# A change to a kernel

A Trainium2 kernel in Tile. Each change is traced through the code before it is run; then its result is given, and at the end why.

## The inputs

From the reference program:

~~~python
D_MODEL = 1024
BATCH = 1
SEQ = 512
DEPTH = 1
DEC_BATCH = 1
DEC_SEQ = 64
PAST_LEN = 1024
CHUNK = 64
EPS = 1e-6
D_FF = 4096
SSD_HEADS = 16
SSD_HEAD_DIM = 64
SSD_WIDTH = SSD_HEADS * SSD_HEAD_DIM
SSD_GROUPS = 4
SSD_STATE = 128
SSD_CONV = 4
SSD_CONV_DIM = SSD_WIDTH + 2 * SSD_GROUPS * SSD_STATE
ATT_HEADS = 8
ATT_HEAD_DIM = 64
ATT_WIDTH = ATT_HEADS * ATT_HEAD_DIM
ATT_LEFT_CHUNKS = 8
ATT_PAST = ATT_LEFT_CHUNKS * CHUNK
REL_CLIP = 128
MLSTM_HEADS = 4
MLSTM_HEAD_DIM = 128
MLSTM_WIDTH = MLSTM_HEADS * MLSTM_HEAD_DIM
IN_SIZES = (SSD_WIDTH, SSD_CONV_DIM, SSD_HEADS,
            ATT_WIDTH, ATT_WIDTH, ATT_WIDTH,
            MLSTM_WIDTH, MLSTM_WIDTH, MLSTM_WIDTH, MLSTM_WIDTH, MLSTM_HEADS, MLSTM_HEADS,
            3 * D_MODEL)
IN_DIM = sum(IN_SIZES)
kernel_name = "hybrid_streaming_ssd_band_mlstm_step"
~~~

The reference program's inputs, by name, type and shape:

~~~text
x_prompt: float32 [1, 512, 1024]
x_sample: float32 [1, 64, 1024]
cache_attn_k: float32 [1, 1, 512, 8, 64]
cache_attn_v: float32 [1, 1, 512, 8, 64]
state_ssd: float32 [1, 1, 16, 64, 128]
state_ssd_conv: float32 [1, 1, 3, 2048]
state_mlstm_c: float32 [1, 1, 4, 128, 128]
state_mlstm_n: float32 [1, 1, 4, 128]
state_mlstm_m: float32 [1, 1, 4]
norm_ffn1: float32 [1, 1024]
w_ffn1_in: float32 [1, 1024, 8192]
w_ffn1_out: float32 [1, 4096, 1024]
norm_mix: float32 [1, 1024]
w_in: float32 [1, 1024, 9752]
ssd_conv_w: float32 [1, 4, 2048]
ssd_conv_b: float32 [1, 2048]
ssd_dt_bias: float32 [1, 16]
ssd_a_log: float32 [1, 16]
ssd_d: float32 [1, 16]
ssd_norm: float32 [1, 1024]
attn_rel_bias: float32 [1, 257, 8]
mlstm_gate_bias: float32 [1, 8]
mlstm_norm: float32 [1, 512]
w_proj_ssd: float32 [1, 1024, 1024]
w_proj_attn: float32 [1, 512, 1024]
w_proj_mlstm: float32 [1, 512, 1024]
w_out: float32 [1, 1024, 1024]
norm_ffn2: float32 [1, 1024]
w_ffn2_in: float32 [1, 1024, 8192]
w_ffn2_out: float32 [1, 4096, 1024]
final_norm: float32 [1024]
~~~

## The kernel

This version passes the check below. Parts that the changes do not touch are left out, as marked.

~~~python
from collections import deque
from contextlib import ExitStack, contextmanager, nullcontext
from functools import partial
import numpy as np
import concourse.bass as bass
import concourse.tile as tile
from concourse import mybir
from concourse.masks import make_identity
F32 = mybir.dt.float32
F32R = mybir.dt.float32r
AF = mybir.ActivationFunctionType
ALU = mybir.AluOpType
AX = mybir.AxisListType
T = 576
TP = 512
HALVES = ((0, 256), (256, 320))
CH = [(0, 128), (128, 128), (256, 128), (384, 128), (512, 64)]
NB = 63
NS = 115
FH = 288
NPLAIN = 4
BUFS = {"g": 9, "t": 5, "P": 4, "Q": 2, "bias": 2}
FBUFS = {"P": 5, "g": 5, "s": 3}
WBUFS = {"wr": 5, "wx": 4, "wy": 2, "ph": 6, "pl": 6}
PBUFS = {"s": 2, "x": 2, "v": 1}
NWARM = 14
AHEAD = 5
EVAC = 300
NGATES = {10: 0, 11: 4}
STAY = (8, 9, 10, 11)
ORDER = [(c[0], int(c[1])) for c in "a0 a1 m0 s0 a2 a3 s1 m1 s2 m2 s3 m3".split()]
TC = {"schedule_with_timeline_sim": True}
C_G1, C_GM, C_GS, C_G2, C_GF = 0, 8, 16, 24, 32
C_D = 40
C_CW = 48
C_CB = 112
C_ML = 128
C_GB = 132
C_AL = 183
C_M0 = 134
C_CS = 135
C_N = 203
O_Z, O_X, O_B, O_C, O_DT = 0, 1024, 2048, 2560, 3072
O_AQ, O_AK, O_AV = 3088, 3600, 4112
O_MQ, O_MK, O_MV, O_MO, O_MI, O_MF = 4624, 5136, 5648, 6160, 6672, 6676
O_GS, O_GA, O_GM = 6680, 7704, 8728
class Rows(list):
    def __getitem__(self, at):
        p, k, t = at
        return super().__getitem__(k)[p, t]
class Hybrid:
    def __init__(self, ctx, tc, I, O):
        self.tc, self.nc, self.I, self.O = tc, tc.nc, I, O
        self.op = None
        self.stay = {}
        self.plan = []
        self.splan = []
        self.ahead = {}
        self.pin = {}
        self.b_i = 0
        self.behind = 0
        self.jobs, self.gap, self.side = deque(), 0, iter(())
        nc = self.nc
        self.const = ctx.enter_context(tc.tile_pool(name="const", bufs=1))
        self.dram = ctx.enter_context(tc.tile_pool(name="scr", bufs=1, space=bass.MemoryType.DRAM))
        c = self.const
        self.R1 = c.tile([128, 8, T], F32, name="R1")
        self.rs = c.tile([128, T], F32, name="rs")
        self.small = ctx.enter_context(tc.tile_pool(name="small", bufs=8, reuse_waits="tile"))
        self.wt = ctx.enter_context(tc.tile_pool(name="wt", bufs=1, reuse_waits="tile"))
        self.xs = self.dram.tile([128, 8, T], F32, name="xs")
        self.ys = [self.dram.tile([128, T], F32, name=f"ys{i}") for i in range(16)]
        self.gs = [self.dram.tile([128, T], F32, name=f"gs{i}") for i in range(24)]
        self.scr = self.dram.tile([24, T], F32, name="scr_rows")
    @contextmanager
    def pools(self, name, **which):
        with ExitStack() as s:
            for n, kw in which.items():
                kw = kw or {}
                setattr(self, n, s.enter_context(self.tc.tile_pool(name=name + n, bufs=1, reuse_waits="tile", **kw)))
            yield
    PS = dict(space=bass.MemoryType.PSUM)
    def operand_tiles(self, pool):
        TG, ops = {}, {}
        for group in ((self.T_X1,), (self.T_X4,), (self.T_X3, self.T_A11), (self.T_A22,), (self.T_A21, self.T_X2)):
            n = len(group)
            hl = [pool.tile([128, n, 4, FH], F32R, name=f"T{p}{n}{group[0]}") for p in "HL"]
            TG[group[0]] = hl
            for i, t in enumerate(group):
                ops[t] = [v[:, i, :, :] for v in hl]
        return TG, ops
    def pair_of(self, pool, shape, names):
        return [pool.tile(shape, F32R, name=n) for n in names]
    @contextmanager
    def ffn_phase(self, name):
        with self.wide(name), self.pools(name, tp=None, wp=None):
            self.mixer = False
            self.TG, self.T = self.operand_tiles(self.tp)
            self.hidden = ExitStack()
            self.hidden_tiles(name)
            yield
            self.hidden.close()
    @contextmanager
    def wide(self, name):
        with self.pools(name, acc=self.PS, psp=self.PS):
            self.pbufs = {"x": 2}
            self.banks, self.bank_i = 6, 0
            yield
    def hidden_tiles(self, name):
        self.hidden.close()
        self.hidden.enter_context(self.pools(name, yp=dict(side="right"), qp=dict(side="right")))
        self.sqp = self.qp, {"na": 1, "sq": 2}
        self.YH, self.YL = self.pair_of(self.yp, [128, 8, T], ("YH", "YL"))
    def t(self, tag, shape=(128, T)):
        pool = self.gp if tag == "g" else self.fp
        return pool.tile(list(shape), F32, name=tag, tag=tag, bufs=BUFS[tag])
    def P(self, shape=(128, T)):
        pool, bufs = (self.fp, BUFS["P"]) if self.mixer else (self.wp, FBUFS["P"])
        return pool.tile(list(shape), F32, name="P", tag="P", bufs=bufs)
    def Q(self, shape=(128, 5, 128)):
        return self.fp.tile(list(shape), F32, name="Q", tag="Q", bufs=BUFS["Q"])
    def unit(self, shape, tag, bufs):
        return self.fp.tile(list(shape), F32, name=tag, tag=tag, bufs=bufs)
    def b(self, step, r0):
        i = 2 + self.b_i % 2 * 3
        self.b_i += 1
        self.nc.scalar.dma_start(self.R1[:, i:i + 2, :], self.rows(r0, 128, step))
        return [self.R1[:, i + j, :] for j in range(3)]
    def bank(self):
        i = self.bank_i % self.banks
        self.bank_i += 1
        return self.acc.tile([128, 512], F32, name="acc", tag=f"acc{i}", bufs=1)
    def half_bank(self, i):
        return self.acc.tile([128, 512], F32, name="acc", tag=f"acc{i}", bufs=1)[:, :FH]
    def ps(self, tag):
        return self.psp.tile([128, 512], F32, name="ps_" + tag, tag=tag, bufs=self.pbufs[tag])
    def squares(self, tag):
        pool, bufs = self.sqp
        if pool is self.op:
            return self.op.tile([128, T], F32, name=bufs[tag], tag=bufs[tag], bufs=2)[:, :320]
        return pool.tile([128, 320], F32, name=tag, tag=tag, bufs=bufs[tag])
    def sm(self):
        return self.small.tile([128, 8], F32, name="sm", tag="sm")
    def setup(self):
        nc, c = self.nc, self.const
        self.cst = c.tile([128, C_N], F32, name="cst")
        self.ones = c.tile([128, 128], F32, name="ones")
        nc.gpsimd.memset(self.ones, 1.0)
        self.mhalf = c.tile([128, 1], F32, name="mhalf")
        nc.gpsimd.memset(self.mhalf, -0.5)
        nc.gpsimd.tensor_tensor(self.sm()[:, 0:2], self.ones[:, 0:2], self.mhalf.broadcast_to([128, 2]), op=ALU.pow)
        warm = self.ps("x")
        for _ in range(NWARM):
            nc.tensor.matmul(warm[:, :128], self.ones, self.ones, start=True, stop=True)
        self.ident = c.tile([128, 128], F32, name="ident")
        make_identity(nc, self.ident)
        self.mask = c.tile([128, 128], F32, name="mask")
        nc.gpsimd.affine_select(out=self.mask, in_=self.ones, compare_op=ALU.is_ge, fill=0.0,
                                base=0, pattern=[[1, 128]], channel_multiplier=-1)
        self.zero = c.tile([128, 3], F32, name="zero")
        nc.gpsimd.memset(self.zero, 0.0)
    def weights(self, desc):
        if desc in self.ahead:
            return self.ahead.pop(desc)
        i = len(self.plan)
        self.plan.append(desc)
        return [self.weight_half(i, c) for c in (0, 512)]
    def weight_half(self, i, c):
        w = self.ring("wr")
        self.wload = self.nc.sync.dma_start(w, self.I["wblk"][i][:, c:c + 512]).ins
        return self.parts(w)
    def ring(self, tag, dt=F32, shape=(128, 512)):
        pool = self.gp if tag == "wy" else self.wt
        return pool.tile(list(shape), dt, name=tag, tag=tag, bufs=WBUFS[tag])
    def parts(self, src):
        return self.split(src, self.ring("ph", F32R), self.ring("pl", F32R))
    def col(self, name, n0):
        return (name, 0, 1024, n0, 128), [(0, 128, 8)]
    def matmuls(self, ps, h, parts, c0, step, nk, xh, xl, k0, ks=None):
        nc = self.nc
        a, n = HALVES[h]
        for k in ks or range(nk):
            o = k * step + c0
            hi, lo = parts[o // 512]
            wsl = slice(o % 512, o % 512 + 128)
            for i, (wt, xx) in enumerate(((hi, xh), (hi, xl), (lo, xh))):
                nc.tensor.matmul(ps[:, :n], wt[:, wsl], xx[:, k0 + k, a:a + n],
                                 start=(k == 0 and i == 0), stop=(k == nk - 1 and i == 2))
    def gemm(self, tiles, xh, xl, k0=0, half_major=False, order=(0, 1), beside=0):
        if half_major:
            wt = {}
            for h in order:
                if h == order[0] and beside:
                    a, n = HALVES[h]
                    made = []
                    for desc, outs in tiles[:beside]:
                        wt[desc] = self.weights(desc)
                        made.append((wt[desc], self.bank(), outs[0][1]))
                    for k in range(8):
                        for parts, ps, _ in made:
                            self.matmuls(ps, h, parts, 0, 128, 8, xh, xl, k0, (k,))
                    for _, ps, evac in made:
                        evac(h, ps[:, :n], slice(a, a + n))
                for desc, outs in tiles[beside if h == order[0] else 0:]:
                    if desc not in wt:
                        wt[desc] = self.weights(desc)
                    for c0, evac in outs:
                        a, n = HALVES[h]
                        ps = self.bank()
                        with (self.tc.issue_after(self.pin.pop(desc)) if desc in self.pin else nullcontext()):
                            self.matmuls(ps, h, wt[desc], c0, desc[4], desc[2] // 128, xh, xl, k0)
                        evac(h, ps[:, :n], slice(a, a + n))
            return
        for desc, outs in tiles:
            wt = self.weights(desc)
            for c0, evac in outs:
                for h in range(2):
                    a, n = HALVES[h]
                    ps = self.bank()
                    self.matmuls(ps, h, wt, c0, desc[4], desc[2] // 128, xh, xl, k0)
                    evac(h, ps[:, :n], slice(a, a + n))
    def split(self, src, hi, lo):
        self.cast = self.nc.scalar.copy(hi, src).ins
        self.nc.vector.tensor_tensor(lo, src, hi.bitcast(F32), op=ALU.subtract)
        return hi, lo
    def sumsq(self, x, k, h, acc, first=None):
        nc = self.nc
        a, n = HALVES[h]
        if first is True or first is None and k == 0:
            nc.scalar.activation(acc[:, :n], x[:, k, a:a + n], AF.Square)
            return
        sq = self.squares("sq")
        nc.scalar.activation(sq[:, :n], x[:, k, a:a + n], AF.Square)
        nc.vector.tensor_tensor(acc[:, :n], acc[:, :n], sq[:, :n], op=ALU.add)
    def rsqrt(self, r, src, m, scale, eps=1e-6):
        nc = self.nc
        first = nc.vector.tensor_scalar(r[:, :m], src, scale, eps, op0=ALU.mult, op1=ALU.add)
        second = nc.gpsimd.tensor_tensor(r[:, :m], r[:, :m], self.mhalf.broadcast_to([128, m]), op=ALU.pow)
        return first.ins, second.ins
    def total(self, sqs, n, pt):
        for c in range((n + 127) // 128):
            L = min(128, n - c * 128)
            for i, sq in enumerate(sqs):
                last = self.nc.tensor.matmul(pt[:L, c:c + 1], sq[:, c * 128:c * 128 + L], self.ones[:, 0:1],
                                             start=(i == 0), stop=(i == len(sqs) - 1))
        return last.ins
    def spread(self, pt, n):
        nc = self.nc
        r = self.sm()
        m = n // 128
        first = self.rsqrt(r, pt[:, :m], m, 1.0 / 1024)
        if n % 128:
            nc.vector.tensor_scalar(r[:64, m:m + 1], pt[:64, m:m + 1], 1.0 / 1024, 1e-6, op0=ALU.mult, op1=ALU.add)
            nc.gpsimd.tensor_tensor(r[:64, m:m + 1], r[:64, m:m + 1], self.mhalf[:64], op=ALU.pow)
        ps = self.ps("x")
        for c in range((n + 127) // 128):
            L = min(128, n - c * 128)
            nc.tensor.matmul(ps[:, c * 128:c * 128 + L], r[:L, c:c + 1].broadcast_to([L, 128]), self.ident[:L, :L],
                             start=True, stop=True)
        return ps, first
    def scaled(self, x, g0, hi, lo, k, sl, tile=False):
        nc = self.nc
        g = self.cst[:, g0 + k:g0 + k + 1]
        x = x if tile else x[:, k, sl]
        first = nc.scalar.activation(hi[:, k, sl], x, AF.Copy, scale=g)
        nc.vector.scalar_tensor_tensor(lo[:, k, sl], x, g, hi[:, k, sl].bitcast(F32),
                                       op0=ALU.mult, op1=ALU.subtract)
        return first.ins
    def norm(self, x, g0, hi, lo):
        nc = self.nc
        with self.tc.high_priority(offset=1500):
            for h, (a, n) in enumerate(HALVES):
                sl = slice(a, a + n)
                acc = self.squares("na")
                for k in range(8):
                    self.scaled(x, g0, hi, lo, k, sl)
                    self.sumsq(x, k, h, acc)
                pt = self.ps("x")
                self.total([acc], n, pt)
                nc.scalar.copy(self.rs[:, sl], self.spread(pt, n)[0][:, :n])
    def norm_first(self, x, g0, hi, lo, pin):
        nc, tc = self.nc, self.tc
        after = []
        for h, (a, n) in enumerate(HALVES):
            sl = slice(a, a + n)
            sq = self.s0.tile([128, 8, n], F32, name="sq0", tag=f"sq{h}")
            pt = self.ps("x")
            with ExitStack() as order:
                for i in after:
                    order.enter_context(tc.issue_after(i))
                with (nullcontext() if h else tc.issue_after(self.cast_first[0])):
                    for k in range(8):
                        scaled = self.scaled(x, g0, hi, lo, k, sl)
                if h == 0:
                    order.enter_context(tc.issue_after(scaled))
                    order.enter_context(tc.issue_after(self.cast_first[1]))
                for k in range(8):
                    nc.scalar.activation(sq[:, k, :], x[:, k, sl], AF.Square)
                    if k:
                        nc.vector.tensor_tensor(sq[:, 0, :], sq[:, 0, :], sq[:, k, :], op=ALU.add)
                with tc.high_priority(offset=1500):
                    last = self.total([sq[:, 0, :]], n, pt)
                    if h == 0:
                        self.pin[pin] = last
                    ps, after = self.spread(pt, n)
                    nc.scalar.copy(self.rs[:, sl], ps[:, :n])
    def norm_out(self, x, g0, out):
        nc = self.nc
        with self.tc.high_priority(offset=1500):
            for h in (1, 0):
                a, n = HALVES[h]
                sl = slice(a, a + n)
                acc = self.squares("na")
                pt = self.ps("x")
                for k in range(8):
                    if h == 0 and k == 7:
                        sq = self.squares("sq")
                        nc.scalar.activation(sq[:, :n], x[:, k, sl], AF.Square)
                        self.total([acc, sq], n, pt)
                    else:
                        self.sumsq(x, k, h, acc)
                    nc.scalar.activation(x[:, k, sl], x[:, k, sl], AF.Copy, scale=self.cst[:, g0 + k:g0 + k + 1])
                if h:
                    self.total([acc], n, pt)
                    ps, _ = self.spread(pt, n)
                    rb = self.rs[:, :320]
                    nc.scalar.copy(rb, ps[:, :n])
                else:
                    r = self.sm()
                    self.rsqrt(r, pt[:, :2], 2, 1.0 / 1024)
        tr = [self.bank() for _ in range(4)]
        for k in range(8):
            for c in range(2):
                nc.tensor.transpose(tr[2 * c + k // 4][:, (k % 4) * 128:(k % 4 + 1) * 128],
                                    x[:, k, c * 128:(c + 1) * 128], self.ident)
        for i in range(4):
            o = self.ring("wr")
            if i % 2:
                nc.vector.tensor_scalar(o, tr[i], r[:, i // 2:i // 2 + 1], None, op0=ALU.mult)
            else:
                nc.scalar.activation(o, tr[i], AF.Copy, scale=r[:, i // 2:i // 2 + 1])
            eng = nc.sync if i % 2 else nc.scalar
            eng.dma_start(out[0][i // 2 * 128:(i // 2 + 1) * 128, i % 2 * 512:(i % 2 + 1) * 512], o)
        a, n = HALVES[1]
        sl = slice(a, a + n)
        for k in range(8):
            eng = nc.gpsimd if k % 2 else nc.vector
            eng.tensor_tensor(x[:, k, sl], x[:, k, sl], rb, op=ALU.mult)
            if k % 4 == 3:
                nc.sync.dma_start(out[1].rearrange("(k p) t -> p k t", p=128)[:, k - 3:k + 1, :], x[:, k - 3:k + 1, sl])
    def operands(self, x, g0, kk):
        nc = self.nc
        put = lambda src, t: self.split(src, *(v[:, :, kk, :] for v in self.TG[t]))
        buf = lambda tag: self.op.tile([128, 2, FH], F32, name=tag, tag=tag, bufs=2)
        b1, b2 = buf("xk"), buf("xk")
        for xk, k in ((b1, kk), (b2, kk + 4)):
            nc.vector.scalar_tensor_tensor(xk.rearrange("p h t -> p (h t)"), x[:, k, :],
                                           self.cst[:, g0 + k:g0 + k + 1], self.rs, op0=ALU.mult, op1=ALU.mult)
        put(b1[:, 0:1, :], self.T_X4)
        put(b2[:, 1:2, :], self.T_X1)
        d1 = buf("xd")
        nc.vector.tensor_tensor(d1, b1, b2[:, 1:2, :].broadcast_to([128, 2, FH]), op=ALU.subtract)
        put(d1, self.T_X3)
        d2 = buf("xd")
        nc.vector.tensor_tensor(d2[:, 0, :], b1[:, 1, :], b1[:, 0, :], op=ALU.subtract)
        nc.vector.tensor_tensor(d2[:, 1, :], b2[:, 0, :], b1[:, 0, :], op=ALU.subtract)
        put(d2, self.T_A21)
        d3 = buf("xd")[:, 0:1, :]
        nc.vector.tensor_tensor(d3, b2[:, 1:2, :], b2[:, 0:1, :], op=ALU.subtract)
        put(d3, self.T_A22)
    T_X3, T_A11, T_A21, T_X2, T_A22, T_X4, T_X1 = range(7)
    def fetch_sums(self, desc):
        nc = self.nc
        i = len(self.splan)
# ... lines 375 to 384 left out
        def add():
            with self.tc.issue_after(self.sums_after):
                nc.gpsimd.dma_start(x12, src[:, 1:3, :], accum_op=ALU.add)
        return {"x12": x12, "src": src}, add
    def fetch(self, raw):
        for q in (2, 3, 0) if self.mixer else (0, 2, 3):
            raw[q] = self.ring("wr")
            self.nc.sync.dma_start(raw[q], raw["src"][:, q, :])
    def operand(self, raw, t):
        x12 = raw["x12"]
        add = lambda o, one, two: self.nc.gpsimd.tensor_tensor(o, one, two, op=ALU.add)
# ... lines 396 to 405 left out
        return self.parts({self.T_X1: x12[:, 0, :], self.T_X2: x12[:, 1, :], self.T_X3: x3, self.T_X4: x4,
                           self.T_A11: raw[0], self.T_A22: raw[2], self.T_A21: raw[3]}[t])
    def stream(self, seq, order, banks):
        uses = [(n - d, t) for n in range(len(seq) + 1) for d, t in order if 0 <= n - d < len(seq)]
        raw, ops, st, begin = {}, {}, {}, {}
        def make(n, t):
            for m in range(n, min(n + 3, len(seq))):
                if m not in raw:
                    raw[m], begin[m] = self.fetch_sums(seq[m][0])
                if m in begin and (m < n + 2 or t == self.T_X3):
                    begin.pop(m)()
                if m < n + 2 and 0 not in raw[m]:
                    self.fetch(raw[m])
            ops[n, t] = self.operand(raw[n], t)
# ... lines 420 to 433 left out
    def pairs(self, seq):
        nc = self.nc
        order = ((0, self.T_X1), (0, self.T_A11), (1, self.T_A22), (0, self.T_X4), (0, self.T_X3), (1, self.T_X2),
                 (0, self.T_A21))
        H = (slice(0, FH), slice(FH, T))
        def tmp(ps, scale):
            o = self.gp.tile([128, FH], F32, name="uv", tag="uv", bufs=4)
            with self.tc.high_priority(offset=EVAC):
                nc.scalar.activation(o, ps, AF.Copy, scale=scale)
            return o
        def emit(ps, scale, other=None, op=None):
            def go(dst, a=0, b=FH, func=None):
                with self.tc.high_priority(offset=EVAC):
                    if other is None:
                        nc.scalar.activation(dst, ps[:, a:b], func or AF.Copy, scale=scale)
                        return
                    nc.vector.scalar_tensor_tensor(dst, ps[:, a:b], scale, other[:, a:b], op0=ALU.mult, op1=op)
                if func:
                    nc.scalar.activation(dst, dst, func)
            return go
# ... lines 454 to 475 left out
    def tick(self):
        next(self.side, None)
        if self.gap:
            self.gap -= 1
        while not self.gap and self.jobs:
            gap = next(self.jobs[0], None)
            if gap is None:
                self.jobs.popleft()
            else:
                self.gap = gap
    def drain(self):
        for _ in self.side:
            pass
        for job in self.jobs:
            for _ in job:
                pass
        self.jobs.clear()
    def plain(self, tiles, half_major=False):
        def evac(scale, put):
            def go(h, ps, sl):
                def emit(dst, a=0, b=None, func=None):
                    b = ps.shape[1] if b is None else b
                    self.nc.vector.scalar_tensor_tensor(dst, ps[:, a:b], scale, self.rs[:, sl.start + a:sl.start + b],
                                                        op0=ALU.mult, op1=ALU.mult)
                    if func:
                        self.nc.scalar.activation(dst, dst, func)
                put(h, sl, emit)
            return go
        self.gemm([((name, 0, 1024, c, 128), [(0, evac(scale, put))]) for (name, c), scale, put in tiles],
                  self.XH, self.XL, half_major=half_major)
    def product(self, ps, ops, moving, start):
        self.tick()
        hi, lo = ops
        th, tl = moving
        for kk in range(4):
            wsl = slice(kk * 128, (kk + 1) * 128)
            for i, (wt, xx) in enumerate(((hi, th), (hi, tl), (lo, th))):
                self.nc.tensor.matmul(ps, wt[:, wsl], xx[:, kk, :], start=(start and kk == 0 and i == 0),
                                      stop=(kk == 3 and i == 2), skip_group_check=True)
    def swiglu(self, done):
        nc = self.nc
        s = {}
        def on(t, ps):
            if t == self.T_X1:
                s["g"] = self.wp.tile([128, 2, FH], F32, name="g", tag="g", bufs=FBUFS["g"])
# ... lines 521 to 539 left out
    def residual(self, x, m, done):
        parts = {self.T_X1: (0, 1, 0.5), self.T_A11: (0, 1, 0.5), self.T_X3: (1, 1, -0.5), self.T_X4: (1, 0, 0.5),
                 self.T_A22: (1, 0, -0.5), self.T_A21: (1, 1, 0.5), self.T_X2: (0, 0, 0.5)}
        def on(t, ps):
            e, h, scale = parts[t]
            o = x[:, 2 * m + e, h * FH:(h + 1) * FH]
            self.nc.vector.scalar_tensor_tensor(o, ps, scale, o, op0=ALU.mult, op1=ALU.add)
            if t == self.T_X2 and done:
                done()
        return on
# ... lines 550 to 567 left out
    def hidden_parts(self, slot, g):
        self.split(g.rearrange("p h t -> p (h t)"), self.YH[:, slot, :], self.YL[:, slot, :])
        yield 1
    def ffn(self, x, g0, win, wout, name, last=(0, 1)):
        nc = self.nc
        rs = self.rs
        def evac_a(box):
            def go(h, ps, sl):
                s = self.op.tile([128, 320], F32, name="s", tag="s", bufs=FBUFS["s"])
                n = ps.shape[1]
                nc.vector.tensor_tensor(s[:, :n], ps, rs[:, sl], op=ALU.mult)
                nc.scalar.activation(s[:, :n], s[:, :n], AF.Silu)
                turn = nc.gpsimd.tensor_tensor(s[:, :n], s[:, :n], rs[:, sl], op=ALU.mult)
                if box is boxes[1]:
                    self.sums_after = turn.ins
                box[h] = s
            return go
        def evac_b(box):
            def go(h, ps, sl):
                n = ps.shape[1]
                if h == 0:
                    box["g"] = self.wp.tile([128, 2, FH], F32, name="g", tag="g", bufs=FBUFS["g"])
                g = box["g"].rearrange("p h t -> p (h t)")
                nc.vector.tensor_tensor(g[:, sl], ps, box[h][:, :n], op=ALU.mult)
            return go
        def evac_o(ot):
            def go(h, ps, sl):
                nc.vector.scalar_tensor_tensor(x[:, ot, sl], ps, 0.5, x[:, ot, sl], op0=ALU.mult, op1=ALU.add)
            return go
        def at(c, j):
            return (8 * c + (j if c == 3 else j % 2 * 4 + j // 2)) * 128
        boxes = [{} for _ in range(NPLAIN)]
        tiles = []
        for j, box in enumerate(boxes):
            tiles.append(((win, 0, 1024, at(0, j), 128), [(0, evac_a(box))]))
            tiles.append(((win, 0, 1024, 4096 + at(0, j), 128), [(0, evac_b(box))]))
        with self.pools(name, op=None):
            self.gemm(tiles[:3], self.YH, self.YL, half_major=True, beside=2 if name == "a" else 0)
            for k in range(4):
                self.operands(x, g0, k)
                self.gemm(tiles[3 + k:4 + k], self.YH, self.YL)
                if k == 1:
                    self.loads_after = self.wload
            self.gemm(tiles[7:], self.YH, self.YL)
        def second_tiles():
            self.hidden.close()
            self.hidden.enter_context(self.pools(name, yp=dict(side="right")))
            _, self.T2 = self.operand_tiles(self.yp)
        second_tiles()
        got, free = {}, [True]
        def flush():
            if not free[0]:
                return
            for c, j in sorted(got):
                if c == 3:
                    self.jobs.append(self.hidden_parts(j, got.pop((c, j))))
                elif j % 2 == 0 and (c, j + 1) in got:
                    self.jobs.append(self.hidden_operands(j // 2, got.pop((c, j)), got.pop((c, j + 1))))
                    if j == 6:
                        free[0] = False
        def unit(c, j):
            def done(g):
                got[c, j] = g
                flush()
            return (win, 0, 4096 + at(c, j), at(c, j)), self.T, self.swiglu(done)
        def out(c, m):
            def done():
                free[0] = True
                if c == 2:
                    self.hidden_tiles(name)
                flush()
            return (wout, 1024 * c, 256 * m, 256 * m + 128), self.T2, self.residual(x, m, done if m == 3 else None)
# ... lines 640 to 643 left out
        for c in range(1, 4):
            seq += [unit(c, j) for j in range(2)] + [out(c - 1, m) for m in range(4)] + [unit(c, j) for j in range(2, 8)]
        order = ((0, self.T_X1), (1, self.T_A22), (0, self.T_A11), (1, self.T_A21), (0, self.T_X3), (1, self.T_X2),
                 (0, self.T_X4))
        self.stream(seq, order, lambda n: {self.T_X1: n % 3, self.T_A11: 3, self.T_X4: 4 + n % 2})
# ... lines 649 to 655 left out
    def gates(self, pre):
# ... lines 657 to 660 left out
        ps = self.ps("x")
# ... lines 662 to 666 left out
        S = X[:, :, 0:20]
# ... lines 668 to 689 left out
        ps = self.ps("x")
# ... lines 691 to 697 left out
        ps, ps2 = self.ps("x"), self.ps("s")
# ... lines 699 to 706 left out
        ms = self.small.tile([128, 8], F32, name="ms", tag="ms", bufs=1)
# ... lines 708 to 723 left out
        mo = self.small.tile([128, 2], F32, name="mo", tag="mo", bufs=1)
# ... lines 725 to 730 left out
        ps = self.ps("x")
# ... lines 732 to 735 left out
    def rows(self, r0, n, step=0):
        return bass.AP(self.scr.tensor, self.scr.offset + r0 * T, [[0, n]] + [[step * T, 2]] * bool(step) + [[1, T]])
    def attn_gemm(self, i):
        nc = self.nc
        out, count = {}, {}
        def put(then):
            def go(h, sl, emit):
                if then not in out:
                    out[then] = self.t("g")
                emit(out[then][:, sl])
                count[then] = count.get(then, 0) + 1
                if count[then] == 2 and then != "q":
                    nc.sync.dma_start(self.O[then][i * 128:(i + 1) * 128, :], out[then])
            return go
        tiles = [(("w_in", O_AQ + i * 128), 0.125, put("q")),
                 (("w_in", O_AK + i * 128), 1.0, put("k")), (("w_in", O_AV + i * 128), 1.0, put("v"))]
        return tiles, out
    def tok_major(self, src, dst, c0=0, s0=512):
        nc = self.nc
        ps = self.ps("x")
        for c in range(4):
            nc.tensor.transpose(ps[:, c * 128:(c + 1) * 128], src[:, c * 128:(c + 1) * 128], self.ident)
        with self.tc.high_priority(offset=EVAC):
            nc.scalar.copy(dst[:, 0:4, c0:c0 + 128], ps.rearrange("p (c f) -> p c f", f=128))
        ps2 = self.ps("x")
        nc.tensor.transpose(ps2[0:64, 0:128], src[:, s0:s0 + 64], self.ident)
        with self.tc.high_priority(offset=EVAC):
            nc.vector.tensor_copy(dst[0:64, 4, c0:c0 + 128], ps2[0:64, 0:128])
    def attn(self, i, t):
        nc = self.nc
        q, kT, vT = t["q"], t["k"], t["v"]
        H = (slice(0, 64), slice(64, 128))
# ... lines 768 to 783 left out
        y = self.t("t")
        def scaled(P, nk, total):
            r = self.sm()
            nc.vector.reciprocal(r[:, 0:1], total)
            nc.scalar.activation(P[:, :nk], P[:, :nk], AF.Copy, scale=r[:, 0:1])
        def turned(P, nk):
            PT = self.Q()
            for k0 in range(0, nk, 512):
                pt = self.ps("x")
                n = min(512, nk - k0)
                L = min(n, 128)
# ... lines 795 to 836 left out
        for c in range(4):
            PT = [turned(P, 128 * (c + 1)) for P in Ps]
# ... lines 839 to 847 left out
        PT = turned(Ps[0], 576)
# ... lines 849 to 860 left out
        def put(key, func=None):
            def go(hf, sl, emit):
                if key not in out:
                    out[key] = self.t("g")
                emit(out[key][:, sl], func=func)
            return go
        tiles = [(("w_in", off + h * 128), sc, put(d, f))
                 for off, d, sc, f in ((O_MK, "k", 128 ** -0.5, None), (O_MV, "v", 1.0, None), (O_MQ, "q", 1.0, None),
                                       (O_MO, "o", 0.5, AF.Tanh))]
        return tiles, out
    def ml(self, h, t):
        nc = self.nc
        q, k, v, o = t["q"], t["k"], t["v"], t["o"]
        nmB, eiB, _ = self.b(4, 16 + h)
# ... lines 875 to 884 left out
        D = self.P()
# ... lines 886 to 907 left out
        C = None
        for c, (a, n) in enumerate(CH):
            if c == 4:
                C = C0
# ... lines 912 to 926 left out
            C = C2
# ... lines 928 to 990 left out
        def zed(j, col):
            return ("w_in", col), 1.0, lambda h, sl, emit: emit(self.R1[:, j, sl])
        tiles = [conv("B", 8 + g, O_B + g * 128), conv("C", 12 + g, O_C + g * 128),
                 conv("x0", 2 * g, O_X + g * 256), conv("x1", 2 * g + 1, O_X + g * 256 + 128),
                 zed(0, O_Z + g * 256), zed(1, O_Z + g * 256 + 128)]
        return tiles, out
    def ssd(self, g, t):
# ... lines 998 to 1005 left out
        last = nc.scalar.activation(self.R1[:, 0, :], self.R1[:, 0, :], AF.Silu)
# ... lines 1007 to 1013 left out
        ps = self.ps("s")
# ... lines 1015 to 1019 left out
        ps = self.ps("s")
# ... lines 1021 to 1023 left out
        self.tok_major(Bf, bt, s0=515)
        yield 1
        st = lambda: self.unit([128, 128], "st", 7)
        for j in range(2):
# ... lines 1028 to 1091 left out
            D = self.cst[:, C_D + 2 * g + j:C_D + 2 * g + j + 1]
# ... lines 1093 to 1109 left out
            R = self.R1[:, j, :]
# ... lines 1111 to 1125 left out
    def ssd_norm(self):
        self.nc.sync.dma_start(self.O["co"], self.co)
        yield 2
        for (a, n), acc in zip(HALVES, self.ss):
            pt = self.ps("x")
            self.total([acc], n, pt)
            yield 1
            self.nc.scalar.copy(self.rs[:, a:a + n], self.spread(pt, n)[0][:, :n])
            yield 1
    def merge_gates(self, i):
        nc = self.nc
        def put(n):
            box = []
            def go(h, sl, emit):
                if not box:
                    box.append(self.t("g"))
                emit(box[0][:, sl], func=AF.Tanh)
                box.append(h)
                if n in STAY:
                    self.stay[n] = box[0]
                elif len(box) == 3:
                    nc.sync.dma_start(self.gs[n], box[0])
            return go
        return [(("w_in", O_GS + n * 128), 0.5, put(n)) for n in (2 * i, 2 * i + 1)]
    def merge(self):
        nc, tc = self.nc, self.tc
        def rows():
            return [Rows(self.mp.tile([128, T], F32R, name=f"Y{v}", tag=f"{v}{i}", bufs=1) for i in range(8)) for v in "HL"]
        ys = [self.mp.tile([128, T], F32, name="y", tag="y", bufs=4) for _ in range(4)]
        YH, YL = rows()
        merged = self.mp.tile([128, 8, T], F32, name="merged")
        ZH, ZL = [Rows(self.xp.tile([128, T], F32R, name=f"Z{v}{i}") for i in range(8)) for v in "HL"]
        def load(src):
            y = ys.pop() if ys else self.mp.tile([128, T], F32, name="y", tag="y", bufs=4)
            nc.gpsimd.dma_start(y, src)
            return y
        gates = deque((8 * b + n) for b in (1, 2, 0) for n in range(8))
        loaded = deque()
        def fill(n):
            while gates and len(loaded) < n:
                i = gates.popleft()
                if i in STAY:
                    y = self.stay[i]
                else:
                    y = self.t("g")
                    self.last = nc.gpsimd.dma_start(y, self.gs[i]).ins
                loaded.append((i, y))
        def put(n, branch):
            box = {}
            def go(h, ps, sl):
                if not box:
                    i, box["t"] = loaded.popleft()
                    assert i == 8 * branch + n
                    fill(5)
                t = box["t"][:, sl]
                o = merged[:, n, sl] if branch == 1 else t
                nc.vector.scalar_tensor_tensor(o, t, 1.0, ps, op0=ALU.add, op1=ALU.mult)
                if branch != 1:
                    nc.gpsimd.tensor_tensor(merged[:, n, sl], merged[:, n, sl], t, op=ALU.add)
            return go
        def heads(*which):
            for i in which:
                y = self.early[i] if i < 4 else load(self.ys[i])
                if i < 4:
                    self.split(y, YH[:, i, :], YL[:, i, :])
                else:
                    self.scaled(y, C_ML - 4, YH, YL, i, slice(0, T), tile=True)
        def half(branch, which):
            w = ("w_proj_attn", "w_proj_mlstm")[branch - 1]
            for m in which:
                self.gemm([((w, 0, 512, m * 256, 256), [(e * 128, put(2 * m + e, branch)) for e in range(2)])],
                          YH, YL, k0=4 * branch - 4)
        def ssd(which):
            for k in which:
                y = load(self.ys[8 + k])
                nc.vector.scalar_tensor_tensor(y, y, self.cst[:, C_GS + k:C_GS + k + 1], self.rs,
                                               op0=ALU.mult, op1=ALU.mult)
                self.split(y, ZH[:, k, :], ZL[:, k, :])
        with tc.high_priority(offset=1500):
# ... lines 1205 to 1215 left out
        tiles = [(("w_proj_ssd", 0, 1024, n * 128, 128), [(0, put(n, 0))]) for n in range(8)]
        self.gemm(tiles[:4], ZH, ZL)
        with tc.issue_after(self.last):
            for k in range(0, 8, 2):
                nc.gpsimd.dma_start(self.R1[:, k:k + 2, :], self.xs[:, k:k + 2, :])
        self.gemm(tiles[4:5], ZH, ZL)
        self.gemm(tiles[5:], ZH, ZL, half_major=True)
        XH, XL = rows()
        for a, n in HALVES:
# ... lines 1225 to 1227 left out
        def res(n):
            def go(h, ps, sl):
                nc.vector.scalar_tensor_tensor(self.R1[:, n, sl], ps, 0.5, self.R1[:, n, sl], op0=ALU.mult, op1=ALU.add)
            return go
        tiles = [(("w_out", 0, 1024, n * 128, 128), [(0, res(n))]) for n in range(8)]
        self.gemm(tiles[:3], XH, XL, half_major=True)
        self.gemm(tiles[3:5], XH, XL)
        self.gemm(tiles[5:], XH, XL, half_major=True)
    def run(self):
        nc, tc = self.nc, self.tc
        x = self.R1
        with self.ffn_phase("a"):
            xin = self.I["xT"].rearrange("(k p) t -> p k t", p=128)
            with self.pools("a0", s0=None):
                self.setup()
                first = [("w_ffn1_in", 0, 1024, c, 128) for c in (0, 4096, 512)]
                self.plan += first[:2]
                parts = {}
                nc.sync.dma_start(self.cst, self.I["cst"])
                parts[0, 0] = self.weight_half(0, 0)
                self.cast_first = [self.cast]
                for k in range(0, 8, 2):
                    eng = nc.sync if k == 2 else nc.scalar
                    eng.dma_start(x[:, k:k + 2, 0:256], xin[:, k:k + 2, 0:256])
                for i, c in ((1, 0), (0, 512), (1, 512)):
                    parts[i, c] = self.weight_half(i, c)
                self.cast_first.append(self.cast)
                nc.scalar.activation(self.sm(), self.ones[:, 0:8], AF.Silu)
                for i in range(2):
                    self.ahead[first[i]] = [parts[i, c] for c in (0, 512)]
                self.ahead[first[2]] = self.weights(first[2])
                for k in range(0, 8, 4):
                    nc.sync.dma_start(x[:, k:k + 4, 256:576], xin[:, k:k + 4, 256:576])
                self.norm_first(x, C_G1, self.YH, self.YL, first[2])
            self.ffn(x, C_G1, "w_ffn1_in", "w_ffn1_out", "a")
            for a, n in HALVES:
                for k in range(0, 8, 2):
                    nc.sync.dma_start(self.xs[:, k:k + 2, a:a + n], x[:, k:k + 2, a:a + n])
        self.mixer = True
        with self.pools("m", gp=dict(side="right")):
            with self.pools("m", tp=None):
                self.TG, self.T = self.operand_tiles(self.tp)
                self.co = self.gp.tile([128, 16, 6], F32, name="co")
                self.TM = self.gp.tile([128, 5, 128], F32, name="TM")
                nc.gpsimd.memset(self.TM, 1.0)
                self.branches(x)
            with self.wide("mm"), self.pools("mm", mp=None, xp=None):
                self.merge()
        self.behind = WBUFS["wx"]
        with self.ffn_phase("c"):
            self.norm(x, C_G2, self.YH, self.YL)
            self.ffn(x, C_G2, "w_ffn2_in", "w_ffn2_out", "c", last=(1, 0))
            self.norm_out(x, C_GF, (self.O["y0"], self.O["y1"]))
        assert (len(self.plan), len(self.splan)) == (NB, NS), (len(self.plan), len(self.splan))
    def branches(self, x):
        nc = self.nc
        units = {"a": (self.attn_gemm, self.attn), "m": (self.ml_gemm, self.ml), "s": (self.ssd_gemm, self.ssd)}
        got = {u: units[u[0]][0](u[1]) for u in ORDER[:2]}
        with self.wide("m0"), self.pools("m0", xp=None, op=None):
            self.sqp = self.op, {"na": "xd", "sq": "xk"}
            self.XH, self.XL = self.pair_of(self.xp, [128, 8, T], ("XH", "XL"))
            self.norm(x, C_GM, self.XH, self.XL)
            tiles = [t for u in ORDER[:2] for t in got[u][0]]
            self.plain(tiles[:3], half_major=True)
            for n, t in enumerate(tiles[3:]):
                self.operands(x, C_GM, n)
# ... lines 1294 to 1296 left out
            def put_gate(h, sl, emit):
                emit(pre[:, sl])
                nc.vector.tensor_scalar(pre[:, sl], pre[:, sl], self.cst[:, C_GB:C_GB + 1], None, op0=ALU.add)
            self.plain([(("gate", 0), 1.0, put_gate)])
        with self.pools("m", acc=self.PS, psp=self.PS, fp=None):
            self.pbufs = PBUFS
            self.sqp = self.fp, {"sq": 2}
            na = self.fp.tile([128, T], F32, name="sumsq")
            self.ss = [na[:, a:a + n] for a, n in HALVES]
            def queue(n):
                self.jobs.append(units[ORDER[n][0]][1](ORDER[n][1], got[ORDER[n]][1]))
                if n == len(ORDER) - 1:
                    self.jobs.append(self.ssd_norm())
# ... lines 1310 to 1326 left out
_INS = {"xT": (1024, T), "wblk": (NB, 128, 1024), "sblk": (NS, 128, 2048), "cst": (128, C_N), "bias": (128, 8, 256), "ckT": (512, 512),
        "cv": (512, 512), "s0": (128, 1024), "mc0": (4, 128, 129)}
_OUTS = {"y0": (256, 1024), "y1": (1024, T - 256), "k": (512, T), "v": (512, T), "s": (2, 128, 1024), "co": (128, 16, 6),
         "c": (2, 4, 128, 129), "m": (4, 2)}
def build(tc, I, O):
    with ExitStack() as ctx:
        k = Hybrid(ctx, tc, I, O)
        k.run()
    return k.plan, k.splan
def pack(plans, inp):
    plan, splan = plans
# ... lines 1338 to 1349 left out
    for i, (n, r0, nr, c0, ncol) in enumerate(plan):
# ... lines 1351 to 1358 left out
    cst = np.zeros((128, C_N), f32)
# ... lines 1360 to 1381 left out
def unpack(r):
    y1, k, v = (np.ascontiguousarray(r[n].T) for n in ("y1", "k", "v"))
    y = np.concatenate([r["y0"], y1], axis=0)
    res = [y[:TP].reshape(1, TP, 1024), y[TP:].reshape(1, 64, 1024)]
    for i, sl in enumerate((slice(0, TP), slice(TP, T))):
        n = sl.stop - sl.start
        res += [k[sl].reshape(1, 1, n, 8, 64), v[sl].reshape(1, 1, n, 8, 64),
                r["s"][i].T.reshape(1, 1, 16, 64, 128),
                r["co"][:, :, 3 * i:3 * i + 3].transpose(2, 1, 0).reshape(1, 1, 3, 2048),
                r["c"][i, :, :, :128].reshape(1, 1, 4, 128, 128), r["c"][i, :, :, 128].reshape(1, 1, 4, 128),
                r["m"][:, i].reshape(1, 1, 4)]
    return tuple(np.ascontiguousarray(x) for x in res)
def kernel(**inputs):
    import concourse.bacc as bacc
    from concourse.bass_utils import run_bass_kernel_spmd
    nc = bacc.Bacc("TRN2", target_bir_lowering=False, num_devices=1, dynamic_dma_scratch_size=8192)
    I = {k: nc.dram_tensor("in_" + k, s, F32, kind="ExternalInput").ap() for k, s in _INS.items()}
    O = {k: nc.dram_tensor("out_" + k, s, F32, kind="ExternalOutput").ap() for k, s in _OUTS.items()}
    with tile.TileContext(nc, **TC) as tc:
        plan = build(tc, I, O)
    arrays = {"in_" + k: v for k, v in pack(plan, inputs).items()}
    r = run_bass_kernel_spmd(nc, [arrays], core_ids=[0]).results[0]
    return unpack({k: r["out_" + k] for k in _OUTS})
~~~

## The check

Each version is built for the chip and then run in the instruction-level simulator with its race detector on. The run must end, and the outputs must be finite and agree with the reference within bounds. A version can fail by a data race, a semaphore race, a deadlock, NaN or inf, wrong values, a read of memory that it has not written, or a refusal by the build. The simulator fills memory that was never written with NaN and refuses most reads of bytes that still belong to an earlier tile. Tile gives a tile its slot at its first write; tiles of one tag take their slots in the order in which the code first writes them, while other ready work may be reordered; a deadlock over slots is found when the kernel is built.

## Change 1, to the kernel above

~~~diff
--- before.py
+++ after.py
@@ -56,7 +56,7 @@
         self.plan = []
         self.splan = []
         self.ahead = {}
-        self.pin = {}
+        self.between = None
         self.b_i = 0
         self.behind = 0
         self.jobs, self.gap, self.side = deque(), 0, iter(())
@@ -184,31 +184,35 @@
             hi, lo = parts[o // 512]
             wsl = slice(o % 512, o % 512 + 128)
             for i, (wt, xx) in enumerate(((hi, xh), (hi, xl), (lo, xh))):
-                nc.tensor.matmul(ps[:, :n], wt[:, wsl], xx[:, k0 + k, a:a + n],
-                                 start=(k == 0 and i == 0), stop=(k == nk - 1 and i == 2))
-    def gemm(self, tiles, xh, xl, k0=0, half_major=False, order=(0, 1), beside=0):
+                last = nc.tensor.matmul(ps[:, :n], wt[:, wsl], xx[:, k0 + k, a:a + n],
+                                        start=(k == 0 and i == 0), stop=(k == nk - 1 and i == 2))
+        return last.ins
+    def gemm(self, tiles, xh, xl, k0=0, half_major=False, order=(0, 1), between=None):
         if half_major:
             wt = {}
             for h in order:
-                if h == order[0] and beside:
+                if h == order[0] and between:
                     a, n = HALVES[h]
                     made = []
-                    for desc, outs in tiles[:beside]:
+                    for desc, outs in tiles:
                         wt[desc] = self.weights(desc)
                         made.append((wt[desc], self.bank(), outs[0][1]))
-                    for k in range(8):
-                        for parts, ps, _ in made:
-                            self.matmuls(ps, h, parts, 0, 128, 8, xh, xl, k0, (k,))
+                    for group in (made[:2], made[2:]):
+                        for k in range(8):
+                            for parts, ps, _ in group:
+                                last = self.matmuls(ps, h, parts, 0, 128, 8, xh, xl, k0, (k,))
+                    with self.tc.issue_after(last):
+                        between()
                     for _, ps, evac in made:
                         evac(h, ps[:, :n], slice(a, a + n))
-                for desc, outs in tiles[beside if h == order[0] else 0:]:
+                    continue
+                for desc, outs in tiles:
                     if desc not in wt:
                         wt[desc] = self.weights(desc)
                     for c0, evac in outs:
                         a, n = HALVES[h]
                         ps = self.bank()
-                        with (self.tc.issue_after(self.pin.pop(desc)) if desc in self.pin else nullcontext()):
-                            self.matmuls(ps, h, wt[desc], c0, desc[4], desc[2] // 128, xh, xl, k0)
+                        self.matmuls(ps, h, wt[desc], c0, desc[4], desc[2] // 128, xh, xl, k0)
                         evac(h, ps[:, :n], slice(a, a + n))
             return
         for desc, outs in tiles:
@@ -278,7 +282,7 @@
                 pt = self.ps("x")
                 self.total([acc], n, pt)
                 nc.scalar.copy(self.rs[:, sl], self.spread(pt, n)[0][:, :n])
-    def norm_first(self, x, g0, hi, lo, pin):
+    def norm_first(self, x, g0, hi, lo):
         nc, tc = self.nc, self.tc
         after = []
         for h, (a, n) in enumerate(HALVES):
@@ -299,9 +303,9 @@
                     if k:
                         nc.vector.tensor_tensor(sq[:, 0, :], sq[:, 0, :], sq[:, k, :], op=ALU.add)
                 with tc.high_priority(offset=1500):
-                    last = self.total([sq[:, 0, :]], n, pt)
                     if h == 0:
-                        self.pin[pin] = last
+                        yield
+                    self.total([sq[:, 0, :]], n, pt)
                     ps, after = self.spread(pt, n)
                     nc.scalar.copy(self.rs[:, sl], ps[:, :n])
     def norm_out(self, x, g0, out):
@@ -602,7 +606,8 @@
             tiles.append(((win, 0, 1024, at(0, j), 128), [(0, evac_a(box))]))
             tiles.append(((win, 0, 1024, 4096 + at(0, j), 128), [(0, evac_b(box))]))
         with self.pools(name, op=None):
-            self.gemm(tiles[:3], self.YH, self.YL, half_major=True, beside=2 if name == "a" else 0)
+            self.gemm(tiles[:3], self.YH, self.YL, half_major=True, between=self.between)
+            self.between = None
             for k in range(4):
                 self.operands(x, g0, k)
                 self.gemm(tiles[3 + k:4 + k], self.YH, self.YL)
@@ -1258,8 +1263,10 @@
                 self.ahead[first[2]] = self.weights(first[2])
                 for k in range(0, 8, 4):
                     nc.sync.dma_start(x[:, k:k + 4, 256:576], xin[:, k:k + 4, 256:576])
-                self.norm_first(x, C_G1, self.YH, self.YL, first[2])
-            self.ffn(x, C_G1, "w_ffn1_in", "w_ffn1_out", "a")
+                steps = self.norm_first(x, C_G1, self.YH, self.YL)
+                next(steps)
+                self.between = lambda: next(steps, None)
+                self.ffn(x, C_G1, "w_ffn1_in", "w_ffn1_out", "a")
             for a, n in HALVES:
                 for k in range(0, 8, 2):
                     nc.sync.dma_start(self.xs[:, k:k + 2, a:a + n], x[:, k:k + 2, a:a + n])
~~~

### Trace

1. The diff, hunk by hunk.
- `__init__`: `self.pin` becomes `self.between = None`.
- `matmuls`: keeps the last matmul and returns `last.ins`. Operands are unchanged.
- `gemm`: `beside` becomes `between`. With it set, the first half multiplies all tiles into held banks, in groups `made[:2]` and `made[2:]`. It then calls `between()` under `issue_after(last)`, evacuates and continues.
- `norm_first`: becomes a generator with one `yield` in half 0, before `self.total`. Touches `sq0`, PSUM tag `x` and `rs`.
- `ffn`: passes `between=self.between`, then clears it.
- `run`: calls `next(steps)`, sets the lambda, and moves `self.ffn(...)` inside `with self.pools("a0", s0=None)`.

2. Names. `self.pin` was read in `gemm` and `norm_first`, and both uses are removed. `self.between` is set in `__init__` before any `ffn`. The "c" phase sees None and takes the ordinary half-major loop, as `beside=0` did. No printed line is left with a missing name.

3. `gemm` in phase "a". `tiles[:3]` has columns `at(0,0)=0`, 4096, and `at(0,1) = (1 % 2 * 4 + 0) * 128 = 512`. These equal `first`, so all three descriptors are popped from `self.ahead`. The plan gains no entry and loses none, so NB stays 63.

The groups hold two tiles and one tile, neither empty, so `last` is bound. For k=0 the call has `ks=(0,)` and starts at i=0; k=7 stops at i=2. Each tile has its own bank, so the three tiles' accumulation groups cannot clear one another's has_written bits. The Trainium skill's PSUM page describes that clearing as reaching the whole bank. `wide` gives 6 banks and three are held; the second half takes the other three. `continue` lies inside the `if`, and at h=1 `wt` already holds all three entries.

4. Does an evacuation read `rs` before it is written? `between()` resumes after the `yield` and runs `total`, `spread` and `nc.scalar.copy(self.rs[:, sl], ...)` for half 0, then all of half 1, before `evac(h, ...)` is traced. The evacuations thus follow the writers of `rs[:, 0:256]` and, later, `rs[:, 256:576]`. Box order also holds: `evac_a(box0)` fills `box[0]` before `evac_b(box0)` reads it.

5. PSUM tag `x` has `{"x": 2}`. Half 0 uses `pt` and the spread tile, and half 1 the next two. `warm` was an earlier user, and nothing reads it. First writes follow trace order: `total` of half 0, its spread, then half 1. The first half's held banks use `acc` tags, so no wait leads from `x` slots to the evacuations and back. PSUM totals 6 + 2 = 8 banks, as before.

6. Suspension. At the `yield`, the half-0 `order` stack and `high_priority` stay open while the first-half matmuls are traced. The held edges point back to `scaled` and `cast_first[1]`, both scalar instructions already traced, so they form no cycle. The order stack is then closed inside the later `issue_after(last)`, which is out of nesting order. How the builder keeps that state is not printed, and nothing is rested on it.

7. Lifetime of `s0`. Before, the `with self.pools("a0", s0=None)` block ended ahead of `self.ffn`, so its bytes were free for `op` and later pools. Now it spans the whole of `ffn`. Its tiles are `[128, 8, n]` F32 with tags `sq0` and `sq1`: 8×256×4 = 8192 and 8×320×4 = 10240, together 18432 bytes per partition. Do they fit beside everything else?

8. The tightest moment is after `second_tiles()`. Then `op` is closed, `YH`/`YL` are closed, and `operand_tiles(self.yp)` makes a second full set on the right. Bytes per partition:
- const: `R1` 18432, `rs` 2304, `cst` 812 padded to 832, `ones`, `ident`, `mask` 512 each, `mhalf` and `zero` 32 each: 23168.
- small: `sm` 8×32 = 256 (other tags ignored).
- `wt`: `wr` 5×2048 = 10240; `ph` and `pl` 12×2048 = 24576.
- `tp`: groups of 1, 1, 2, 1, 2 make 7, times two for H and L, times 4×288×4 = 4608: 64512.
- `yp` (`T2`): 64512.
- `wp`: `g` 5×2304 = 11520.

Sum: 23168 + 256 + 10240 + 24576 + 64512 + 64512 + 11520 = 198784.

9. Two items rest on partly left-out lines: `wx` and `P`. `x12` is indexed `x12[:, 0, :]` and `x12[:, 1, :]` and receives `src[:, 1:3, :]` of a 2048-column block, so one such tile is 2×512×4 = 4096. If it is the `wx` ring of 4, that is 16384, giving 215168 without `P`.

The limit is the skill's 224 KiB, 229376, less the 8192 of `dynamic_dma_scratch_size`: 221184. `P` at the default `(128, T)` would add 11520 and make the passing version 226688, above the limit, so that count must be too high. `P` takes a shape argument. With `(128, FH)` it is 5×1152 = 5760 and the passing total is 220928, which fits. The calling line is left out, so `P` may be counted as zero.

10. With `s0` added and `P` at zero: 215168 + 18432 = 233600. This exceeds 221184 and even the full 229376. Can `s0` leave earlier? Its pool closes only at the end of the `with`, after `self.ffn` has returned, and `tp`, `wp`, `s0` and the right-hand `yp` are all open together. Even with only two `wx` slots counted (8192), the sum is 198784 + 8192 + 18432 = 225408, still above 221184. The passing version had at most about 6 KiB to spare here, and 18 KiB was added.

11. The earlier moment, with `op` open: `YH`/`YL` 36864 instead of 64512, and `op` 4608 + 4608 + 3840 = 13056. The sum is 215168 − 64512 + 36864 + 13056 + 18432 = 219008 without `P`, so it is tight but not decisive. The overflow comes with `T2`.

12. Weighing. The arithmetic, bank use, plan order and `rs` ordering of the new interleave hold on the printed lines. The fault that does not depend on any schedule is space: `s0` stays open through `second_tiles`, where both operand sets coexist. It would be met in the build, before any simulation. What remains uncertain is the left-out `wx` shape and whether the allocator could reclaim a dead tile in an open pool. The forecast is a refusal for lack of SBUF.

Verdict before the run: the build refuses it (chance of passing: 10 in 100).

### Result

The version was refused by the build.

~~~text
ValueError: Not enough space for pool "aop" with 12.75 kb per partition, max_allocated=0 in MemoryType.SB. There was 9.03125 kb per partition left
  Pool allocated at kernel.py:80
  line 1408, in kernel: plan = build(tc, I, O)
  line 1339, in build: with ExitStack() as ctx:
~~~

## Trying a fix

Step 7 names the fault: `s0` stays open. Pool "aop" wants 12.75 kb; 9.03125 kb remain beside its 18 kb. The repair closes `s0` after `between` and opens `op` only then, before the evacuations. Step 6's unnested contexts are mended too.

~~~diff
--- before.py
+++ after.py
@@ -202,6 +202,5 @@
                             for parts, ps, _ in group:
                                 last = self.matmuls(ps, h, parts, 0, 128, 8, xh, xl, k0, (k,))
-                    with self.tc.issue_after(last):
-                        between()
+                    between(last)
                     for _, ps, evac in made:
                         evac(h, ps[:, :n], slice(a, a + n))
@@ -303,10 +302,12 @@
                     if k:
                         nc.vector.tensor_tensor(sq[:, 0, :], sq[:, 0, :], sq[:, k, :], op=ALU.add)
-                with tc.high_priority(offset=1500):
-                    if h == 0:
-                        yield
-                    self.total([sq[:, 0, :]], n, pt)
-                    ps, after = self.spread(pt, n)
-                    nc.scalar.copy(self.rs[:, sl], ps[:, :n])
+            if h == 0:
+                yield
+            with ExitStack() as order, tc.high_priority(offset=1500):
+                for i in after:
+                    order.enter_context(tc.issue_after(i))
+                self.total([sq[:, 0, :]], n, pt)
+                ps, after = self.spread(pt, n)
+                nc.scalar.copy(self.rs[:, sl], ps[:, :n])
     def norm_out(self, x, g0, out):
         nc = self.nc
@@ -606,6 +607,11 @@
             tiles.append(((win, 0, 1024, at(0, j), 128), [(0, evac_a(box))]))
             tiles.append(((win, 0, 1024, 4096 + at(0, j), 128), [(0, evac_b(box))]))
-        with self.pools(name, op=None):
-            self.gemm(tiles[:3], self.YH, self.YL, half_major=True, between=self.between)
+        with ExitStack() as late:
+            def between(last):
+                self.between(last)
+                late.enter_context(self.pools(name, op=None))
+            if self.between is None:
+                late.enter_context(self.pools(name, op=None))
+            self.gemm(tiles[:3], self.YH, self.YL, half_major=True, between=between if self.between else None)
             self.between = None
             for k in range(4):
@@ -1244,5 +1250,6 @@
         with self.ffn_phase("a"):
             xin = self.I["xT"].rearrange("(k p) t -> p k t", p=128)
-            with self.pools("a0", s0=None):
+            with ExitStack() as early:
+                early.enter_context(self.pools("a0", s0=None))
                 self.setup()
                 first = [("w_ffn1_in", 0, 1024, c, 128) for c in (0, 4096, 512)]
@@ -1266,5 +1273,9 @@
                 steps = self.norm_first(x, C_G1, self.YH, self.YL)
                 next(steps)
-                self.between = lambda: next(steps, None)
+                def between(last):
+                    with tc.issue_after(last):
+                        next(steps, None)
+                    early.close()
+                self.between = between
                 self.ffn(x, C_G1, "w_ffn1_in", "w_ffn1_out", "a")
             for a, n in HALVES:
~~~

The norm's last read of `s0` is traced before `early.close()`, and `evac_a` first asks for an `op` tile after it, so the two pools follow one another as in the passing version. `T2` then also finds its old space. The pools still close in stack order. The remaining risk is in the held banks and in the priority of the first-half matmuls, which now lie outside `high_priority`; the edges all point to earlier instructions, so no cycle is expected. Chance of passing: 83 in 100.

The patched version passed the check.

The run confirms that the build now places both pools and that the outputs agree; the patched version was not run on a chip. The patch cures the fault for the check and keeps the interleave. It gives up raised priority for the first-half matmuls and the order edges from the half-0 scalar copy into `rs` to `scaled` and `cast_first[1]`. Such an edge binds only instructions on the engine of the one it names, so the half-0 total, which runs on the tensor engine, never had them. The copy still follows both through the squares that the total reads. That regrouping was not run alone.

## Why change 1 failed

The rule comes from the message: pools open together must fit at once, whether or not their tiles are still used. `sq0` and `sq1` are dead after `between()`, yet an open pool kept their bytes. Before change 1 the `with self.pools("a0", s0=None)` block ended ahead of `self.ffn`, so `op` could take them: 27680 bytes were free for its 13056.

On a chip. The build refuses this version, so no program exists and nothing reaches a chip.

The trace in hindsight. The forecast was right. Step 7 decided it: `s0`, 18432 bytes, stays open through `ffn`.

Step 11 is false in "tight but not decisive. The overflow comes with `T2`": the build refused `op` first. With the trace's limit of 221184, 211936 bytes were in use, so `op` brings 224992, not 219008; the missing 5984 lies in items left at zero or out, such as `P`. Step 12 also rests the refusal on `second_tiles`, while the message names pool "aop". The overflow there is real by arithmetic (27648 more bytes needed than `YH` and `YL` give back, 9248 free with `s0` open and `op` closed) but was not run; the patched version closes `s0` first.

Steps 9 and 10 rested on left-out lines for `wx` and `P`. Whether step 6's stack, closed out of nesting, would have done harm stays unsettled: the patched version nests it.

To carry over. When a change keeps a scratch pool open across a later phase, add its bytes to every set of pools open with it, each moment in turn, and treat a total near the limit with uncounted items as a possible overflow.
